# A change to a kernel

A Trainium2 kernel in raw Bass for eight cores. Each change is traced through the code before it is run; then its result is given, and at the end why.

## The inputs

From the reference program:

~~~python
D_MODEL = 1024
BATCH = 1
SEQ = 512
DEPTH = 1
DEC_BATCH = 1
DEC_SEQ = 32
PAST_LEN = 1024
CHUNK = 64
EPS = 1e-6
H_A = 8
Q_LORA = 384
KV_LORA = 256
NOPE = 64
ROPE = 32
V_A = 64
ROPE_THETA = 10000.0
Q_BLOCK = 128
MLA_SCALE = (NOPE + ROPE) ** -0.5
H_B = 8
DH_B = 64
BAND_PREV = 8
BAND = (BAND_PREV + 1) * CHUNK
WINDOW_B = BAND_PREV * CHUNK
REL_CLIP = 256
BAND_SCALE = DH_B ** -0.5
PEER_HEADS = 8
N_KEYS = 128
N_EXPERTS = N_KEYS * N_KEYS
D_KEY = 256
TOPK = 16
PEER_BLOCK = 128
PLE_DIM = 256
IN_SPLITS = (Q_LORA, KV_LORA, ROPE, H_B * DH_B, H_B * DH_B, H_B * DH_B, D_MODEL, D_MODEL)
IN_COLS = sum(IN_SPLITS)
kernel_name = "hybrid_mla_band_peer_stream_step"
_drawn_inputs = setup_inputs
def setup_inputs(seed: int = 0) -> dict:
    key = jax.random.key(seed)
    ks = iter(jax.random.split(key, 40))
    nrm = lambda shape, s=1.0: jax.random.normal(next(ks), shape, jnp.float32) * s
    gain = lambda shape: 1.0 + nrm(shape, 0.05)
    wb = min(WINDOW_B, PAST_LEN)
    return {
        "x_prompt": nrm((BATCH, SEQ, D_MODEL)),
        "x_sample": nrm((DEC_BATCH, DEC_SEQ, D_MODEL)),
        "cache_latent": nrm((DEPTH, DEC_BATCH, PAST_LEN, KV_LORA)),
        "cache_krope": nrm((DEPTH, DEC_BATCH, PAST_LEN, ROPE)),
        "cache_band_k": nrm((DEPTH, DEC_BATCH, wb, H_B, DH_B)),
        "cache_band_v": nrm((DEPTH, DEC_BATCH, wb, H_B, DH_B)),
        "p_prompt": nrm((DEPTH, BATCH, SEQ, PLE_DIM)),
        "p_sample": nrm((DEPTH, DEC_BATCH, DEC_SEQ, PLE_DIM)),
        "g_mix": gain((DEPTH, D_MODEL)),
        "w_in": nrm((DEPTH, D_MODEL, IN_COLS), D_MODEL ** -0.5),
        "g_q_lora": gain((DEPTH, Q_LORA)),
        "g_kv_lora": gain((DEPTH, KV_LORA)),
        "w_uq": nrm((DEPTH, Q_LORA, H_A * (NOPE + ROPE)), Q_LORA ** -0.5),
        "w_uk": nrm((DEPTH, KV_LORA, H_A, NOPE), KV_LORA ** -0.5),
        "w_uv": nrm((DEPTH, KV_LORA, H_A, V_A), KV_LORA ** -0.5),
        "rel_bias": nrm((DEPTH, H_B, 2 * REL_CLIP + 1), 0.1),
        "w_a_proj": nrm((DEPTH, H_A * V_A, D_MODEL), (H_A * V_A) ** -0.5),
        "w_b_proj": nrm((DEPTH, H_B * DH_B, D_MODEL), (H_B * DH_B) ** -0.5),
        "w_out": nrm((DEPTH, D_MODEL, D_MODEL), D_MODEL ** -0.5),
        "g_ffn": gain((DEPTH, D_MODEL)),
        "w_query": nrm((DEPTH, D_MODEL, PEER_HEADS * D_KEY), D_MODEL ** -0.5),
        "sub_keys": nrm((DEPTH, PEER_HEADS, 2, N_KEYS, D_KEY // 2), (D_KEY // 2) ** -0.5),
        "expert_u": nrm((DEPTH, N_EXPERTS, D_MODEL), D_MODEL ** -0.5),
        "expert_v": nrm((DEPTH, N_EXPERTS, D_MODEL), 0.5),
        "g_ple": gain((DEPTH, D_MODEL)),
        "w_ple_gate": nrm((DEPTH, D_MODEL, D_MODEL), D_MODEL ** -0.5),
        "w_ple_proj": nrm((DEPTH, PLE_DIM, D_MODEL), PLE_DIM ** -0.5),
        "g_final": gain((D_MODEL,)),
    }
def setup_inputs(seed=0):
    import zlib
    import numpy as np
    out = dict(_drawn_inputs(seed))
    spreads = {}
    factors = {'g_q_lora': 4.268, 'rel_bias': 3.13, 'g_ple': 6.317}
    for name, (base, spread) in spreads.items():
        noise = np.random.default_rng([zlib.crc32(name.encode()), seed]).standard_normal(out[name].shape)
        drawn = base * np.exp(spread * noise) if base else spread * noise
        out[name] = __import__('jax').numpy.asarray(drawn.astype(out[name].dtype))
    for name, factor in factors.items():
        out[name] = (out[name] * factor).astype(out[name].dtype)
    return out
~~~

## The kernel

This version passes the check below. Parts that the changes do not touch are left out, as marked.

~~~python
from contextlib import ExitStack
import numpy as np
import concourse.bass as bass
from concourse import mybir
F32 = mybir.dt.float32
F32R = mybir.dt.float32r
U32 = mybir.dt.uint32
ALU = mybir.AluOpType
ACT = mybir.ActivationFunctionType
AXX = mybir.AxisListType.X
AXXY = mybir.AxisListType.XY
CORES = 8
P = 128
D = 1024
KD = D // P
SEQ, SAMP, PAST = 512, 32, 1024
T = SEQ + SAMP
H2 = T // 2
CH = SEQ // CORES
OS = SAMP // CORES
R = CH + OS
OWN = SEQ - CH
QL, KVL, NOPE, ROPE = 384, 256, 64, 32
HEADS, PAIRS = 8, 4
NQ, NC = QL // P, KVL // P
LATW = KVL + 2 * ROPE
LATU = KVL + ROPE
LATQ = LATU // 4
MLA_SCALE = float(NOPE + ROPE) ** -0.5
BAND_SCALE = 0.125
WIN = 512
# ... lines 32 to 36 left out
REMOVED = -3e38
EPS = 1e-6
TT = 5
KB = PAST // P + 1
NK = 128
TOPK = 16
BUFS = 6
SLOTS, SLOT = 5, 4096
# ... lines 45 to 59 stand in the diff
GATE_PARTS = (slice(0, 352), slice(352, HALF))
# ... lines 61 to 66 stand in the diff
def pair_of(u):
    return u if u < SAMPLE_UNIT else u - 1
def schedule():
# ... lines 70 to 77 left out
    for u, first, end in ((1, 0, 8), (2, 10, 19), (3, 19, 28), (4, 30, 44)):
        for j in range(ROUTE_PARTS):
            beside[first + j * (end - first) // ROUTE_PARTS].append(("part", u, j))
    first = items.index((SAMPLE_UNIT + 1, 0))
# ... lines 82 to 94 left out
def accumulate(nc, out, pairs):
    n = len(pairs)
    for j, (lhs, rhs) in enumerate(pairs):
        last = nc.tensor.matmul(out, lhs, rhs, start=j == 0, stop=j == n - 1)
    return last
def layer(nc, d):
    with ExitStack() as outer:
        named = {}
        def S(name):
            if name not in named:
                named[name] = outer.enter_context(nc.semaphore(name))
            return named[name]
        def sb(c, name, shape, dtype=F32):
            return c.enter_context(nc.sbuf_tensor(name, shape, dtype))
        ps = outer.enter_context(nc.psum_tensor("banks", [P, 8, 512], F32))
        with ExitStack() as c:
            ring = sb(c, "ring", [P, SLOTS, SLOT])
        ring_low = sb(outer, "ring_low", [P, SLOTS, SLOT], F32R)
        const = sb(outer, "const", [P, C_END])
# ... lines 114 to 118 left out
        with ExitStack() as c:
            h_low = sb(c, "h_low", [P, KD, T], F32R)
            with ExitStack() as first:
# ... lines 122 to 125 left out
                cq_square = sb(first, "cq_square", [P, NQ, R])
                cq_rstd = sb(first, "cq_rstd", [P, R])
                cqT = sb(first, "cqT", [P, NQ, R])
# ... lines 129 to 135 left out
            hn = sb(c, "hn", [P, KD, R])
# ... lines 137 to 141 left out
            lat = sb(c, "lat", [P, TT, LATU])
# ... lines 143 to 167 left out
                probT = sb(late, "probT", [P, 4, SEQ])
                probTS = sb(late, "probTS", [P, KB, SR])
                oS = sb(late, "oS", [P, 512])
                oL = sb(late, "oL", [P, NC, HEADS, R])
            def in_place(tile, shape, letters):
                flat = tile.rearrange(f"p {letters} -> p ({letters})") if letters else tile
                return flat[:, 0:shape[0] * shape[1]].rearrange("p (c t) -> p c t", c=shape[0])
            mergedT, xgT = in_place(cT[:, :, :], (KD, R), "f k"), in_place(qlP[:, :, :, :], (KD, R), "f h t")
            oAT, oBT = in_place(mask[:, :], (PAIRS, R), ""), in_place(krT[:, :], (PAIRS, R), "")
            h_high = sb(c, "h_high", [P, KD, T], F32R)
            w_high = sb(c, "w_high", [P, KD, 512], F32R)
        with ExitStack() as c:
            ple1 = sb(c, "ple1", [P, KD, HALF])
            qT = sb(c, "qT", [P, PAIRS, 2, P])
            x_square = sb(c, "x_square", [P, KD, R])
            qTS = sb(c, "qTS", [P, 2, HEADS * 36])
            score = sb(c, "score", [P, 2, NK])
            top = sb(c, "top", [P, 2, TOPK])
            at = sb(c, "at", [P, 2, TOPK], U32)
            atf = sb(c, "atf", [P, 2, TOPK])
            cand = sb(c, "cand", [P, TOPK * TOPK])
            best = sb(c, "best", [P, TOPK])
            where = sb(c, "where", [P, TOPK], U32)
            part = sb(c, "part", [P, 2, TOPK], U32)
            partf = sb(c, "partf", [P, 2, TOPK])
            hit = sb(c, "hit", [P, 2, TOPK, TOPK])
            rest, left = hit[:, 0, :, :].rearrange("p (s a) b -> p s (a b)", s=2), hit[:, 1, :, :].rearrange("p a b -> p (a b)")
            pick = sb(c, "pick", [P, 2, TOPK])
            pickf = sb(c, "pickf", [P, TOPK])
            total = sb(c, "total", [P, 2])
            idx = sb(c, "idx", [P, PAIRS + 1, TOPK], U32)
# ... lines 199 to 212 left out
            buf = sb(c, "expert_rows", [P, BUFS, 2 * D])
            rep = sb(c, "hf_rep", [P, D])
            repS = sb(c, "hf_repS", [P, D])
# ... lines 216 to 221 stand in the diff
            square2, y2 = buf[:, 0, 0:HALF], gate2
            gate_sample = repS
        def slot_in(name):
            before = [n for n, s in PANELS[1:] if s == SLOT_OF[name]]
            return S(f"slot_in{SLOT_OF[name]}"), 16 * (before.index(name) + 1)
        def panel(name, k, n, first=0):
            return ring[:, SLOT_OF[name], first:first + k * n].rearrange("p (k n) -> p k n", k=k)
        latw = panel("latent", KD, LATU)
        x_in = [panel(name, 2, T, first) for name, first in X_SLOTS]
        uqn, uqr = panel("up", NQ, 512), panel("up", NQ, 512, 1536)
# ... lines 232 to 234 left out
        bias = panel("uv_bias", PAIRS, SEQ, 1024)
        bcK, bcV = panel("band_cache", PAIRS, WIN), panel("band_cache", 4, 512, 2048)
        ple_gate = [panel("ple0", KD, HALF), ple1]
# ... lines 238 to 244 stand in the diff
            return x_in[c // 2][:, c % 2, :]
        def squared(c):
            return square[:, c if c < 2 else 1 + (c - 1) % 3, :]
        B_AT = [(b, slice(j * R, (j + 1) * R)) for b, n in ((2, 4), (3, 2), (4, 2)) for j in range(n)]
        OUT_AT = [(b, slice(j * R, (j + 1) * R)) for b, n in ((6, 4), (7, 2), (0, 1), (1, 1)) for j in range(n)]
        def columns(bank, n, width=R):
# ... lines 251 to 259 left out
        with nc.Block("layer") as block:
            @block.sync
            def _(sp):
                def load(tile, name, sem):
                    sp.dma_start(tile, d[name]).then_inc(S(sem), 16)
                def load_panel(name):
                    before = [n for n, s in PANELS if s == SLOT_OF[name]]
                    if name != before[0]:
                        for sem, value in USED[before[before.index(name) - 1]]:
                            sp.wait_ge(S(sem), value)
                    width = 3072 if name == "uv_bias" else d[name].shape[1]
                    sp.dma_start(ring[:, SLOT_OF[name], 0:width], d[name][:, 0:width]).then_inc(slot_in(name)[0], 16)
                load(gain[:, :], "gains", "gain_in")
                latent_rows = d["latent"].rearrange("p (c n) -> p c n", c=KD)
                for i in range(4):
# ... lines 275 to 282 stand in the diff
                load(gkv[:, :], "gkv", "rope_in")
                sp.wait_ge(S("squared"), KD)
                sp.wait_ge(S("high_ready"), KD)
                sp.wait_ge(S("tail_ready"), KD)
                sp.wait_ge(S("low_ready"), KD)
# ... lines 288 to 291 left out
                sp.dma_start(xT[:, :, :], d["xT"][:, :, OWN:OWN + R]).then_inc(S("tables_in"), 16)
# ... lines 293 to 301 left out
                sp.dma_start(d["o_latent"][CH:R, :], lat[0:OS, 4, 0:KVL]).then_inc(S("own_out"), 16)
                sp.wait_ge(S("krope_ready"), 1)
                sp.dma_start(d["o_krope"][0:CH, :], kr4[CH:P, 3, 0:ROPE]).then_inc(S("own_out"), 16)
                sp.dma_start(d["o_krope"][CH:R, :], kr4[0:OS, 4, 0:ROPE]).then_inc(S("own_out"), 16)
                sp.dma_start(d["o_kept"], d["band_kept"]).then_inc(S("results_out"), 16)
                for name in ("mla_cache", "uv_bias", "band_cache", "a_proj"):
                    load_panel(name)
                sp.wait_ge(S("bandK_in"), 2 * PAIRS)
                sp.dma_start(d["o_bk"], bandK[:, :, OWN:OWN + R]).then_inc(S("own_out"), 16)
                sp.wait_ge(S("bandV_in"), TT + 3)
# ... lines 312 to 330 stand in the diff
                for n in range(2):
                    sp.dma_start(d["o_y"][0:CH, HALF * n:HALF * (n + 1)], y2[CH * n:CH * (n + 1), :]).then_inc(S("results_out"), 16)
                sp.wait_ge(S("results_out"), 64)
            @block.gpsimd
            def _(pool):
                nc.gpsimd.memset(lat[:, 4, :], 0.0).then_inc(S("pool_step"), 1)
                nc.gpsimd.memset(qbS[:, :], 0.0).then_inc(S("pool_step"), 1)
                pool.wait_ge(S("pool_step"), 2)
                nc.gpsimd.memset(block_of[:, :], 0.0).then_inc(S("pool_step"), 1)
                pool.wait_ge(S("pool_step"), 3)
# ... lines 341 to 344 left out
                pool.wait_ge(S("pool_step"), 8)
                nc.gpsimd.memset(biasS[:, :], 0.0).then_inc(S("pool_step"), 1)
                pool.wait_ge(S("pool_step"), 9)
                pool.wait_ge(S("gain_in"), 16)
                for c in range(KD):
                    pool.wait_ge(S(f"x_in{c // 2}"), 32)
                    nc.gpsimd.tensor_scalar(h_tail[:, c, :], x_of(c)[:, OWN:T], gain[:, G_MIX + c:G_MIX + c + 1], None, ALU.mult
                                            ).then_inc(S("tail_ready"), 1)
                for n, name in ((2, "bk"), (4, "bv")):
# ... lines 354 to 361 stand in the diff
                                        ALU.mult).then_inc(S("pool_step"), 1)
                pool.wait_ge(S("hfT_in"), KD)
                pool.wait_ge(S("own_out"), 16 * 7)
                nc.gpsimd.memset(qTS[:, :, :], 0.0).then_inc(S("pool_step"), 1)
                nc.gpsimd.tensor_copy(spread[:, :, :].rearrange("p c (a t) -> p c a t", t=OS),
                                      hfT[:, :, CH:R].unsqueeze(2).to_broadcast([P, KD, SR, OS])).then_inc(S("pool_step"), 1)
                uv_halves = d["uv"].rearrange("e (h d) -> (e h) d", h=2)
                def gather_half(i, half, sem):
                    nc.gpsimd.indirect_dma_start(buf[:, i % BUFS, D * half:D * (half + 1)], None, uv_halves,
                                                 bass.IndirectOffsetOnAxis(idx_half[:, half, i - whole:i - whole + 1], 0)
                                                 ).then_inc(S(sem), 16)
                whole = len(items) - SPLIT
# ... lines 374 to 380 stand in the diff
                        continue
                    which = idxS[:, k:k + 1] if u == SAMPLE_UNIT else idx[:, u, k:k + 1]
                    nc.gpsimd.indirect_dma_start(buf[:, i % BUFS, :], None, d["uv"],
# ... lines 384 to 387 left out
            def _(pe):
                def await_panel(name):
# ... lines 390 to 395 stand in the diff
                    for t in range(TT - 1):
                        nc.tensor.matmul(ps[:, 2 + t, 0:LATU], h_high[:, c, t * P:(t + 1) * P], lat_high[:, c, :],
                                         start=c == 0, stop=False)
                    pe.wait_ge(S("low_ready"), c + 1)
# ... lines 400 to 423 left out
                def two_tiles(bank, at, w, col, rows, start, stop):
                    for n in range(2):
# ... lines 426 to 460 stand in the diff
                    if t == 0:
                        pe.wait_ge(S("bandK_in"), 2 * PAIRS)
                        pe.wait_ge(S("high_ready"), KD + 4)
                    for c in range(KD):
                        nc.tensor.matmul(out, h_high[:, c, rows], w_high[:, c, :], start=c == 0, stop=False)
# ... lines 466 to 474 stand in the diff
                def sample_values():
                    await_panel("bv")
                    pe.wait_ge(S("bandK_in"), 2 * PAIRS - 1)
                    w = panel("bv", KD, 512)
                    for c in range(KD):
                        for a in range(4):
# ... lines 481 to 511 stand in the diff
                for f in range(NC):
                    for j in range(PAIRS):
                        for hh in range(2):
                            r = slice(64 * hh, 64 * hh + 64)
                            last = nc.tensor.matmul(ps[:, (6, 7, 2, 3)[2 * f + hh], j * R:(j + 1) * R],
# ... lines 517 to 527 stand in the diff
                pe.wait_ge(S("qlS_in"), 4)
                for f in range(NC):
                    for t in range(4):
# ... lines 531 to 533 left out
                for f in range(NC):
                    turned(ps[:, 7, f * SAMP:(f + 1) * SAMP], lat[0:SAMP, 4, f * P:(f + 1) * P], SAMP)
                turned(ps[:, 7, NC * SAMP:(NC + 1) * SAMP], kr4[0:SAMP, 4, :], SAMP).then_inc(S("c_turned"), 1)
# ... lines 537 to 548 stand in the diff
                for j in range(PAIRS):
                    two = slice(2 * j, 2 * j + 2)
                    for f in range(NC):
# ... lines 552 to 688 left out
                await_panel("b_proj")
                pe.wait_ge(S("oB_in"), 1)
                pe.wait_ge(S("oBS_in"), 2)
                w = panel("b_proj", PAIRS, D)
                for m in range(KD):
                    for p in range(PAIRS):
# ... lines 695 to 703 stand in the diff
                            pe.wait_ge(S("merged"), 1 + max(0, c // 2 - 1))
                        last = two_tiles(*OUT_AT[m], w[m // 4][:, c, :], (m % 4) * P, mergedT[:, c, :], c == 0, c == KD - 1)
                    if m in (3, 5, 6, 7):
                        last.then_inc(S("out_out"), 1)
                def sample_turned(out, tile):
                    return nc.tensor.transpose(out, tile, const[sr, C_IDENT + CH:C_IDENT + R])
                def rows_in(sample):
                    if not sample:
                        pe.wait_ge(S("x_ready"), 4)
                    for c in range(KD // 2):
                        for n in range(2):
                            if sample:
                                out, rows = ps[sr, 4 + n, c * P:(c + 1) * P], xT[:, 4 * n + c, CH:R]
                            else:
                                out, rows = ps[64 * n:64 * n + 64, 0, c * P:(c + 1) * P], xT[:, 4 * n + c, 0:CH]
# ... lines 719 to 864 left out
            def _(act):
# ... lines 866 to 868 left out
                def done(ins):
                    count[0] += 1
                    ins.then_inc(S("scalar_step"), 1)
                def after():
                    act.wait_ge(S("scalar_step"), count[0])
# ... lines 874 to 883 left out
                for i in range(4):
                    act.wait_ge(S(f"x_in{i}"), 32)
                    for c in (2 * i, 2 * i + 1):
                        nc.scalar.activation(h_high[:, c, :], x_of(c), ACT.Copy, scale=gain[:, G_MIX + c:G_MIX + c + 1]
                                             ).then_inc(S("high_ready"), 1)
                        if c % 2 == 0 and c > 0:
                            nc.scalar.activation(lat_high[:, c:c + 2, :], latw[:, c:c + 2, :], ACT.Copy
                                                 ).then_inc(S("lat_high_ready"), 1)
                    for c in (2 * i, 2 * i + 1):
# ... lines 893 to 900 stand in the diff
                    root(rstd[:, i, :], ps[:, (0, 7)[i], 0:H2], D, "rooted")
                root(rcol[:, 0:TT], ps[:, 7, 300:300 + TT], D, "rooted")
                act.wait_ge(S("pool_step"), 1)
                act.wait_ge(S("inverted"), 1)
                for t in range(TT):
# ... lines 906 to 909 left out
                    else:
                        for a in range(4):
                            r = slice(32 * a, 32 * a + SAMP)
                            part = nc.scalar.activation(lat[0:SAMP, t, LATQ * a:LATQ * (a + 1)], ps[r, 2 + t, 0:LATQ], ACT.Copy,
# ... lines 914 to 979 left out
                def band_softmax(j):
                    act.wait_ge(*((S("band_peaked"), j + 1) if j < PAIRS else (S("sample_peaked"), 2)))
                    tile, shift, total = ((prob[:, j, :], small[:, 24 + j:25 + j], small[:, 32 + j:33 + j]) if j < PAIRS else
# ... lines 983 to 1078 left out
            def _(dve):
                tensor_tensor, tensor_scalar, tensor_copy = nc.vector.tensor_tensor, nc.vector.tensor_scalar, nc.vector.tensor_copy
                count = [0]
                def done(ins):
                    count[0] += 1
                    ins.then_inc(S("vector_step"), 1)
                def after():
                    dve.wait_ge(S("vector_step"), count[0])
# ... lines 1087 to 1095 left out
                for c in range(KD):
                    dve.wait_ge(S("high_ready"), c + 1)
                    nc.vector.scalar_tensor_tensor(h_low[:, c, :], x_of(c), gain[:, G_MIX + c:G_MIX + c + 1],
                                                   h_high[:, c, :].bitcast(F32), ALU.mult, ALU.subtract
                                                   ).then_inc(S("low_ready"), 1)
                    if c % 2 == 0:
                        dve.wait_ge(S("lat_high_ready" if c > 1 else "lat_first_ready"), max(1, c // 2))
                        tensor_tensor(lat_low[:, c:c + 2, :], latw[:, c:c + 2, :], lat_high[:, c:c + 2, :].bitcast(F32),
                                      ALU.subtract).then_inc(S("lat_low_ready"), 1)
                    if c >= 2:
# ... lines 1106 to 1116 stand in the diff
                                  ).then_inc(S("bandK_in"), 1)
                values_low("bk", 1)
                dve.wait_ge(S("rooted"), 3)
                nc.vector.reciprocal(rcol[:, 0:TT], rcol[:, 0:TT]).then_inc(S("inverted"), 1)
                nc.vector.reciprocal(rstd[:, 1, :], rstd[:, 1, :]).then_inc(S("inverted"), 1)
                dve.wait_ge(S("inverted"), 2)
                dve.wait_ge(S("tail_ready"), KD)
                tensor_tensor(hn[:, :, :], h_tail[:, :, 0:R], rstd[:, 1, OWN - H2:OWN - H2 + R].unsqueeze(1).to_broadcast([P, KD, R]),
                              ALU.mult).then_inc(S("hn_ready"), 1)
# ... lines 1126 to 1136 left out
                half = ROPE // 2
# ... lines 1138 to 1167 left out
                for i in (1, 3):
                    dve.wait_ge(S("qlat_out"), i + 1)
                    for tile, cols, sem in ((qlP, slice(0, CH), "qlP_in"), (qlS, slice(CH, R), "qlS_in")):
# ... lines 1171 to 1174 left out
                dve.wait_ge(S("pool_step"), 2)
                for hh in range(2):
                    r = slice(64 * hh, 64 * hh + 64)
# ... lines 1178 to 1188 stand in the diff
                done(nc.vector.tensor_reduce(same_row[:, 0:SR], const[:, C_IDENT:C_IDENT + P].rearrange("p (a r) -> p r a", a=4),
                                             AXX, ALU.add))
                after()
# ... lines 1192 to 1302 left out
                for n, (first, end) in enumerate(((0, 4), (4, 6), (6, KD))):
                    rows = slice(first, end)
# ... lines 1305 to 1314 left out
                for n, (first, end) in enumerate(((0, 4), (4, 6), (6, 7), (7, KD))):
                    rows = slice(first, end)
                    tensor_tensor(xT[:, rows, :], xT[:, rows, :], columns((6, 7, 0, 1)[n], end - first), ALU.add
                                  ).then_inc(S("x_ready"), 1)
                def sixteen(lists):
# ... lines 1320 to 1330 left out
                    yield
                    after()
                    for value, spare, tops, index in lists:
# ... lines 1334 to 1339 stand in the diff
                    dve.wait_ge(S("score_in"), u + 1)
                    yield from sixteen([(score[r, s, :], rest[r, s, :], top[r, s, :], at[r, s, :]) for s in range(2)])
                    tensor_copy(atf[r], at[r]).then_inc(S("score_free"), 1)
                    done(tensor_tensor(cand[r, :].rearrange("p (a b) -> p a b", a=TOPK),
                                       top[r, 0, :].unsqueeze(2).to_broadcast([n, TOPK, TOPK]),
# ... lines 1345 to 1350 stand in the diff
                    done(tensor_copy(total[r, 1:2], best[r, 0:1]))
                    yield
                    after()
                    done(tensor_copy(partf[r], part[r]))
                    tensor_scalar(best[r, :], best[r, :], total[r, 1:2], None, ALU.subtract).then_inc(S("exp_wanted"), 1)
# ... lines 1356 to 1375 left out
                        tensor_copy(idx[r, u, :], pick[r, 0, :]).then_inc(S("idx_ready"), 1)
# ... lines 1377 to 1498 left out
def kernel(**inputs):
# ... lines 1500 to 1512 left out
    every["cq"] = tiled(w_in[:, :o[1]])
# ... lines 1514 to 1521 left out
    lat = v["cache_latent"][0, 0]
    every["mla_cache"] = np.concatenate([tiled(np.ascontiguousarray(lat.T)), tiled(lat)], 1)
    every["cache_krT"] = np.tile(v["cache_krope"][0, 0].T, (4, 1))
    every["a_proj"], every["b_proj"] = tiled(v["w_a_proj"][0]), tiled(v["w_b_proj"][0])
# ... lines 1526 to 1534 left out
    bk, bv = v["cache_band_k"][0, 0].reshape(WIN, 512), v["cache_band_v"][0, 0].reshape(WIN, 512)
    every["band_cache"] = np.concatenate([tiled(np.ascontiguousarray(bk.T)), tiled(bv)], 1)
# ... lines 1537 to 1541 left out
    const = np.zeros((P, C_END), np.float32)
# ... lines 1543 to 1554 left out
    half = ROPE // 2
# ... lines 1556 to 1563 left out
    for core in range(CORES):
# ... lines 1565 to 1567 left out
        rows = np.concatenate([own, ownS])
# ... lines 1569 to 1588 left out
        m["uv_bias"] = np.concatenate([tiled(v["w_uv"][0].reshape(KVL, HEADS * 64)), bias, biasS], 1)
# ... lines 1590 to 1611 left out
~~~

## The check

Each version is built for the chip and then run in the instruction-level simulator with its race detector on. The run must end, and the outputs must be finite and agree with the reference within bounds. A version can fail by a data race, a semaphore race, a deadlock, NaN or inf, wrong values, a read of memory that it has not written, or a refusal by the build. The simulator fills memory that was never written with NaN and refuses most reads of bytes that still belong to an earlier tile.

## Change 1, to the kernel above

~~~diff
--- before.py
+++ after.py
@@ -45,15 +45,15 @@
 C_IDENT, C_ONES, C_IOTA, C_PAIR, C_PAIRS, C_EPS, C_END = 0, 128, 256, 272, 400, 404, 405
 G_MIX, G_Q, G_PLE, G_FFN, G_END = 0, 8, 11, 19, 27
 PANELS = [("latent", 1), ("bk", 3), ("cq", 2), ("gate0", 4), ("up", 0), ("gate1", 1), ("bq", 2), ("gate2", 4), ("gate3", 1),
-          ("bv", 0), ("mla_cache", 2), ("uv_bias", 4), ("band_cache", 3), ("a_proj", 1), ("b_proj", 0), ("out0", 2),
-          ("out1", 4), ("query0", 1), ("query1", 3), ("query2", 0), ("query3", 2), ("ple0", 4)]
+          ("bv", 0), ("mla_cache", 2), ("uv_bias", 4), ("band_cache", 3), ("a_proj", 1), ("b_proj", 0), ("out1", 2),
+          ("query0", 4), ("query1", 3), ("query2", 1), ("query3", 0), ("ple0", 2)]
 SLOT_OF = dict(PANELS)
 X_SLOTS = [("up", 0), ("up", 2 * T), ("up", 4 * T), ("latent", KD * LATU)]
 USED = {"latent": [("lat_out", 5), ("squared", KD)], "cq": [("cq_out", 1)], "gate0": [("gate_out", 1)], "up": [("qlat_out", 4)],
         "gate1": [("gate_out", 2)], "bq": [("bq_out", 1)], "gate2": [("gate_out", 3)], "gate3": [("gate_out", 4)],
         "bk": [("bandK_out", 2 * PAIRS)], "bv": [("bandV_out", TT)], "mla_cache": [("sample_mixed", 1)],
         "uv_bias": [("oA_out", 1), ("biased", 5)], "band_cache": [("sample_mixed", 2)], "a_proj": [("a_out", 2)],
-        "b_proj": [("b_out", 3)], "out0": [("out_out", 4)], "out1": [("out_out", 4)], }
+        "b_proj": [("b_out", 3)], "out1": [("out_out", 4)], }
 UNITS = PAIRS + 1
 SAMPLE_UNIT = 2
 HALF = D // 2
@@ -61,6 +61,7 @@
 ROUTE_PARTS = 16
 EXP_PART = 10
 SAMPLE_STEPS = 9
+WARM = 16
 SPLIT = 2
 def picks_of(u):
     return SR * TOPK // P if u == SAMPLE_UNIT else TOPK
@@ -216,6 +217,7 @@
             keys = sb(c, "keys", [P, 2 * HEADS, NK])
             ple_proj = sb(c, "ple_proj", [P, 2, D])
             spread = y_sample[:, :].rearrange("p (c t) -> p c t", c=KD)
+            out_first = ple1
             spent = qT[:, :, :, :].rearrange("p j s r -> p (j s r)")
             value2 = hfT[:, :, :].rearrange("p c t -> p (c t)")[:, 0:HALF]
             hpT, gate2 = spent[:, 0:HALF].rearrange("p (c t) -> p c t", c=KD), spent[:, HALF:2 * HALF]
@@ -238,7 +240,7 @@
         steps = schedule()
         items = [s[1:] for s in steps if s[0] == "pick"]
         sr = slice(CH, R)
-        W_CUT = KD // 2
+        W_CUT, POOL_CUT = KD // 2, KD - 2
         def low(name):
             return ring_low[:, SLOT_OF[name], 0:KD * 512].rearrange("p (k n) -> p k n", k=KD)
         def x_of(c):
@@ -275,8 +277,11 @@
                     sp.dma_start(x_in[i], d["xT"][:, 2 * i:2 * i + 2, :]).then_inc(S(f"x_in{i}"), 16)
                     cut = slice(2 * i, 2 * i + 2)
                     sp.dma_start(latw[:, cut, :], latent_rows[:, cut, 0:LATU]).then_inc(S(f"x_in{i}"), 16)
+                half = W_CUT * 512
+                sp.dma_start(ring[:, SLOT_OF["bk"], 0:half], d["bk"][:, 0:half]).then_inc(S("bk_first_in"), 16)
                 load(const[:, :], "consts", "const_in")
-                for name in ("bk", "cq", "gate0"):
+                sp.dma_start(ring[:, SLOT_OF["bk"], half:2 * half], d["bk"][:, half:2 * half]).then_inc(slot_in("bk")[0], 16)
+                for name in ("cq", "gate0"):
                     load_panel(name)
                 load(rope_k[:, :, :], "rope_k", "rope_in")
                 load(rope_q[:, :], "rope_q", "rope_in")
@@ -312,19 +317,21 @@
                 sp.dma_start(d["o_bv"][0:CH, :], bandV[CH:P, 3, :]).then_inc(S("own_out"), 16)
                 sp.dma_start(d["o_bv"][CH:R, :], bandV[0:OS, 4, :]).then_inc(S("own_out"), 16)
                 load_panel("b_proj")
-                load(ple1[:, :, :], "ple1", "last_in")
+                sp.dma_start(out_first[:, :, :].rearrange("p k n -> p (k n)"), d["out0"]).then_inc(S("out_first_in"), 16)
                 load(keys[:, :, :], "keys", "ffn_in")
                 load(ple_proj[:, :, :], "ple_proj", "last_in")
-                for name in ("out0", "out1", "query0"):
+                for name in ("out1", "query0"):
                     load_panel(name)
                 sp.wait_ge(S("prob_turned"), 2 * PAIRS)
                 sp.wait_ge(S("own_out"), 16 * 7)
-                load_panel("query1")
+                for name in ("query1", "query2", "query3"):
+                    load_panel(name)
+                sp.wait_ge(S("query_out"), 1)
+                load_panel("ple0")
+                load(ple1[:, :, :], "ple1", "last_in")
                 load(g_fin[:, :], "g_fin", "last_in")
                 load(pT[:, :, :], "pT", "last_in")
                 load(g_fin2[:, :], "g_fin2", "last_in")
-                for name in ("query2", "query3", "ple0"):
-                    load_panel(name)
                 sp.wait_ge(S("sample_y_ready"), 1)
                 sp.dma_start(d["o_y"][sr, :], y_sample[sr, :]).then_inc(S("results_out"), 16)
                 sp.wait_ge(S("y_ready"), 1)
@@ -354,8 +361,8 @@
                     pool.wait_ge(S("high_ready"), KD + n)
                     if name == "bv":
                         pool.wait_ge(S("bandV_out"), 1)
-                    nc.gpsimd.tensor_tensor(low(name)[:, W_CUT:KD, :], panel(name, KD, 512)[:, W_CUT:KD, :],
-                                            w_high[:, W_CUT:KD, :].bitcast(F32), ALU.subtract).then_inc(S("tail_ready"), 1)
+                    nc.gpsimd.tensor_tensor(low(name)[:, POOL_CUT:KD, :], panel(name, KD, 512)[:, POOL_CUT:KD, :],
+                                            w_high[:, POOL_CUT:KD, :].bitcast(F32), ALU.subtract).then_inc(S("tail_ready"), 1)
                 pool.wait_ge(S("tables_in"), 16 * 3)
                 pool.wait_ge(S("bandV_out"), TT)
                 nc.gpsimd.tensor_tensor(xgT[:, :, :], xT[:, :, :], gain[:, G_FFN:G_FFN + KD].unsqueeze(2).to_broadcast([P, KD, R]),
@@ -374,7 +381,9 @@
                 for i, (u, k) in enumerate(items):
                     if i >= BUFS:
                         pool.wait_ge(S("expert_used"), i - BUFS + 1)
-                    if k == 0:
+                    if (u, k) == (0, 0):
+                        pool.wait_ge(S("first_idx"), 1)
+                    if k == (8 if u == 0 else 0):
                         pool.wait_ge(S("idx_ready"), u + 1)
                     if i >= whole:
                         gather_half(i, 0, f"expert_in{i % BUFS}")
@@ -390,6 +399,9 @@
                     pe.wait_ge(*slot_in(name))
                 def turned(out, tile, n):
                     return nc.tensor.transpose(out, tile, const[0:n, C_IDENT:C_IDENT + n])
+                pe.wait_ge(S("pool_step"), 1)
+                for _ in range(WARM):
+                    nc.tensor.matmul(ps[:, 1, 0:P], lat[:, 4, 0:P], lat[:, 4, P:2 * P], start=True, stop=True)
                 for c in range(KD):
                     pe.wait_ge(S("lat_high_ready" if c > 1 else "lat_first_ready"), max(1, c // 2))
                     pe.wait_ge(S("high_ready"), c + 1)
@@ -426,35 +438,53 @@
                         last = nc.tensor.matmul(ps[64 * n:64 * n + 64, bank, at], w[:, col + 64 * n:col + 64 * n + 64], rows,
                                                 start=start, stop=stop)
                     return last
+                def column_out(bank, w, rows, m, first=0):
+                    for c in range(rows.shape[1]):
+                        last = two_tiles(bank, slice(m * R, (m + 1) * R), w[:, c, :], first + m * P, rows[:, c, :],
+                                         c == 0, c == rows.shape[1] - 1)
+                    return last
                 def columns_out(bank, w, rows, n, first=0):
                     for m in range(n):
-                        for c in range(rows.shape[1]):
-                            last = two_tiles(bank, slice(m * R, (m + 1) * R), w[:, c, :], first + m * P, rows[:, c, :],
-                                             c == 0, c == rows.shape[1] - 1)
+                        last = column_out(bank, w, rows, m, first)
                     return last
-                def band_keys(i):
-                    if i == 0:
-                        pe.wait_ge(S("high_ready"), KD + 2)
-                    if i == 1:
-                        pe.wait_ge(S("rooted"), 2)
-                    if i >= 2:
-                        pe.wait_ge(S("bandK_in"), i - 1)
+                def band_keys(i, n):
                     b, half = i // 2, i % 2
                     out, f, t = ps[:, 1 - half, 0:H2], slice(b * P, (b + 1) * P), halves(half)
-                    for c in range(KD):
-                        nc.tensor.matmul(out, w_high[:, c, f], h_high[:, c, t], start=c == 0, stop=False)
-                    for c in range(KD):
-                        nc.tensor.matmul(out, w_high[:, c, f], h_low[:, c, t], start=False, stop=False)
-                    for c in range(KD):
-                        if i == 0 and c == 0:
-                            pe.wait_ge(S("low_ready"), KD + 1)
-                        if i == 0 and c == W_CUT:
-                            pe.wait_ge(S("tail_ready"), KD + 1)
-                        last = nc.tensor.matmul(out, low("bk")[:, c, f], h_high[:, c, t], start=False, stop=c == KD - 1)
-                    last.then_inc(S("bandK_out"), 1)
-                def gate_columns(i, bank):
-                    await_panel(f"gate{i}")
-                    columns_out(bank, panel(f"gate{i}", KD, 512), hn, 4).then_inc(S("gate_out"), 1)
+                    if n == 0:
+                        if i == 0:
+                            pe.wait_ge(S("high_ready"), KD + 2)
+                        if i == 1:
+                            pe.wait_ge(S("rooted"), 2)
+                        if i >= 2:
+                            pe.wait_ge(S("bandK_in"), i - 1)
+                        for c in range(KD):
+                            nc.tensor.matmul(out, w_high[:, c, f], h_high[:, c, t], start=c == 0, stop=False)
+                    if n == 1:
+                        for c in range(KD):
+                            nc.tensor.matmul(out, w_high[:, c, f], h_low[:, c, t], start=False, stop=False)
+                    if n == 2:
+                        for c in range(KD):
+                            if i == 0 and c in (0, W_CUT):
+                                pe.wait_ge(S("low_ready"), KD + (1 if c == 0 else 2))
+                            if i == 0 and c == POOL_CUT:
+                                pe.wait_ge(S("tail_ready"), KD + 1)
+                            last = nc.tensor.matmul(out, low("bk")[:, c, f], h_high[:, c, t], start=False, stop=c == KD - 1)
+                        last.then_inc(S("bandK_out"), 1)
+                def keys_beside(i, bank, w, rows, n, between=None):
+                    for m in range(n):
+                        if m < 3:
+                            band_keys(i, m)
+                        if m == 1 and between:
+                            between()
+                        if m == 0:
+                            yield
+                        last = column_out(bank, w, rows, m)
+                    yield last
+                def gate_beside(i, gate, bank, between=None):
+                    by = keys_beside(i, bank, panel(f"gate{gate}", KD, 512), hn, 4, between)
+                    next(by)
+                    await_panel(f"gate{gate}")
+                    next(by).then_inc(S("gate_out"), 1)
                 def band_values(t):
                     rows, out = slice(t * P, (t + 1) * P), ps[:, t % 2, :]
                     pe.wait_ge(S("bandV_in"), 4 + max(0, t - 1))
@@ -466,9 +496,9 @@
                     for c in range(KD):
                         nc.tensor.matmul(out, h_low[:, c, rows], w_high[:, c, :], start=False, stop=False)
                     for c in range(KD):
-                        if t == 0 and c == 0:
-                            pe.wait_ge(S("low_ready"), KD + 2)
-                        if t == 0 and c == W_CUT:
+                        if t == 0 and c in (0, W_CUT):
+                            pe.wait_ge(S("low_ready"), KD + (3 if c == 0 else 4))
+                        if t == 0 and c == POOL_CUT:
                             pe.wait_ge(S("tail_ready"), KD + 2)
                         last = nc.tensor.matmul(out, h_high[:, c, rows], low("bv")[:, c, :], start=False, stop=c == KD - 1)
                     last.then_inc(S("bandV_out"), 1)
@@ -481,31 +511,33 @@
                             last = nc.tensor.matmul(ps[32 * a:32 * a + SAMP, 1, 0:P], h_tail[:, c, SEQ - OWN:T - OWN],
                                                     w[:, c, a * P:(a + 1) * P], start=c == 0, stop=c == KD - 1)
                     last.then_inc(S("bandV_out"), 1)
-                band_keys(0)
-                band_keys(1)
+                for n in range(3):
+                    band_keys(0, n)
+                by = keys_beside(1, 7, panel("cq", KD, QL), hn, NQ)
+                next(by)
                 await_panel("cq")
                 pe.wait_ge(S("hn_ready"), 1)
                 pe.wait_ge(S("rooted"), 3)
-                columns_out(7, panel("cq", KD, QL), hn, NQ).then_inc(S("cq_out"), 1)
-                band_keys(2)
-                pe.wait_ge(S("cq_squared"), 1)
-                accumulate(nc, ps[:, 7, NQ * R:(NQ + 1) * R], [(const[:, C_ONES:C_ONES + P], cq_square[:, m, :]) for m in range(NQ)]
-                           ).then_inc(S("cq_out"), 1)
+                next(by).then_inc(S("cq_out"), 1)
+                def cq_squares():
+                    pe.wait_ge(S("cq_squared"), 1)
+                    accumulate(nc, ps[:, 7, NQ * R:(NQ + 1) * R], [(const[:, C_ONES:C_ONES + P], cq_square[:, m, :]) for m in range(NQ)]
+                               ).then_inc(S("cq_out"), 1)
                 pe.wait_ge(S("lat_in"), TT)
+                gate_beside(2, 0, 2, cq_squares)
                 pe.wait_ge(S("rope_in"), 16 * 3)
                 for i in range(2):
                     for a in range(4):
                         last = nc.tensor.matmul(ps[32 * a:32 * a + ROPE, 6, i * R:(i + 1) * R], rope_q[:, ROPE * i:ROPE * (i + 1)],
                                                 const[0:R, C_IDENT:C_IDENT + R], start=True, stop=True)
                 last.then_inc(S("rope_turned"), 1)
-                band_keys(3)
-                gate_columns(0, 2)
+                by = keys_beside(3, 3, uqn, cqT, PAIRS)
+                next(by)
                 await_panel("up")
                 pe.wait_ge(S("cqT_in"), NQ)
-                columns_out(3, uqn, cqT, PAIRS).then_inc(S("uq_out"), 1)
+                next(by).then_inc(S("uq_out"), 1)
                 columns_out(4, uqr, cqT, 4).then_inc(S("uq_out"), 1)
-                band_keys(4)
-                gate_columns(1, 5)
+                gate_beside(4, 1, 5)
                 pe.wait_ge(S("qnT_in"), 1)
                 pe.wait_ge(S("rope_turned"), 2)
                 pe.wait_ge(S("gate_in"), 1)
@@ -517,11 +549,11 @@
                                                     ukT[r, j, f * P:(f + 1) * P], qnT[r, j, :], start=True, stop=True)
                             if j == PAIRS - 1:
                                 last.then_inc(S("qlat_out"), 1)
-                band_keys(5)
+                by = keys_beside(5, 4, panel("bq", KD, 512), hn, 4)
+                next(by)
                 await_panel("bq")
                 pe.wait_ge(S("qrope_ready"), 1)
-                columns_out(4, panel("bq", KD, 512), hn, 4).then_inc(S("bq_out"), 1)
-                band_keys(6)
+                next(by).then_inc(S("bq_out"), 1)
                 pe.wait_ge(S("latent_ready"), TT)
                 pe.wait_ge(S("gate_in"), 2)
                 pe.wait_ge(S("qlP_in"), 4)
@@ -537,12 +569,11 @@
                 for t in range(4):
                     last = turned(ps[:, 2, t * P:(t + 1) * P], kr4[:, t, :], P)
                 last.then_inc(S("c_turned"), 1)
-                gate_columns(2, 3)
-                band_keys(7)
-                sample_values()
+                gate_beside(6, 2, 3)
                 pe.wait_ge(S("qbT_in"), 1)
                 pe.wait_ge(S("qbS_in"), 2)
-                gate_columns(3, 4)
+                gate_beside(7, 3, 4)
+                sample_values()
                 MLA_BANK = (5, 6, 7, 2)
                 pe.wait_ge(S("cT_in"), 3)
                 pe.wait_ge(S("cTs_in"), 2)
@@ -695,9 +726,9 @@
                         last = two_tiles(*B_AT[m], w[:, p, :], m * P, oBT[:, p, :], p == 0, p == PAIRS - 1)
                     if m in (3, 5, 7):
                         last.then_inc(S("b_out"), 1)
-                await_panel("out0")
+                pe.wait_ge(S("out_first_in"), 16)
                 await_panel("out1")
-                w = [panel(f"out{n}", KD, 512) for n in range(2)]
+                w = [out_first, panel("out1", KD, 512)]
                 for m in range(KD):
                     for c in range(KD):
                         if m == 0 and c in (0, 4, 6):
@@ -893,8 +924,8 @@
                         if c >= 4:
                             act.wait_ge(S("squares_added"), c - 3)
                         nc.scalar.activation(squared(c), x_of(c), ACT.Square).then_inc(S("squared"), 1)
-                act.wait_ge(*slot_in("bk"))
                 for cut in (slice(0, W_CUT), slice(W_CUT, KD)):
+                    act.wait_ge(*((S("bk_first_in"), 16) if cut.start == 0 else slot_in("bk")))
                     nc.scalar.activation(w_high[:, cut, :], panel("bk", KD, 512)[:, cut, :], ACT.Copy).then_inc(S("high_ready"), 1)
                 for n, i in enumerate((1, 0)):
                     act.wait_ge(S("summed"), n + 1)
@@ -1106,11 +1137,12 @@
                         add_square(c - 1)
                 add_square(KD - 1)
                 def values_low(name, n):
-                    dve.wait_ge(S("high_ready"), KD + n)
                     if name == "bv":
                         dve.wait_ge(S("bandV_out"), 1)
-                    tensor_tensor(low(name)[:, 0:W_CUT, :], panel(name, KD, 512)[:, 0:W_CUT, :], w_high[:, 0:W_CUT, :].bitcast(F32),
-                                  ALU.subtract).then_inc(S("low_ready"), 1)
+                    for m, cut in enumerate((slice(0, W_CUT), slice(W_CUT, POOL_CUT))):
+                        dve.wait_ge(S("high_ready"), KD + n + m)
+                        tensor_tensor(low(name)[:, cut, :], panel(name, KD, 512)[:, cut, :], w_high[:, cut, :].bitcast(F32),
+                                      ALU.subtract).then_inc(S("low_ready"), 1)
                 def band_key(i):
                     dve.wait_ge(S("bandK_out"), i + 1)
                     tensor_tensor(bandK[:, i // 2, halves(i % 2)], ps[:, 1 - i % 2, 0:H2], rstd[:, i % 2, :], ALU.mult
@@ -1178,11 +1210,11 @@
                     tensor_scalar(qbS[r, :].rearrange("p (a x) -> p a x", x=40)[:, :, OS * hh:OS * (hh + 1)],
                                   ps[r, 4, 0:PAIRS * R].rearrange("p (a t) -> p a t", a=PAIRS)[:, :, CH:R], BAND_SCALE, None, ALU.mult
                                   ).then_inc(S("qbS_in"), 1)
-                band_key(6)
                 dve.wait_ge(S("c_turned"), 3)
                 dve.wait_ge(S("tables_in"), 16 * 3)
                 tensor_copy(cTs[:, :, :], columns(7, NC, SAMP)).then_inc(S("cTs_in"), 1)
                 tensor_copy(krS[:, PAST:MLAK], ps[:, 7, NC * SAMP:(NC + 1) * SAMP]).then_inc(S("cTs_in"), 1)
+                band_key(6)
                 band_key(7)
                 values_low("bv", 3)
                 dve.wait_ge(S("const_in"), 16)
@@ -1334,6 +1366,54 @@
                         done(nc.vector.max_index(index[:, 8:16], tops[:, 8:16], spare))
                     yield
                     after()
+                def eight(first):
+                    ks = slice(first, first + 8)
+                    done(tensor_scalar(part[:, 0, ks], where[:, ks], 4, None, ALU.logical_shift_right))
+                    done(tensor_scalar(part[:, 1, ks], where[:, ks], TOPK - 1, None, ALU.bitwise_and))
+                    after()
+                    done(tensor_copy(partf[:, :, ks], part[:, :, ks]))
+                    yield
+                    after()
+                    done(tensor_tensor(hit[:, :, ks, :], partf[:, :, ks].unsqueeze(3).to_broadcast([P, 2, 8, TOPK]),
+                                       const[:, C_IOTA:C_IOTA + TOPK].unsqueeze(1).unsqueeze(1).to_broadcast([P, 2, 8, TOPK]),
+                                       ALU.is_equal))
+                    dve.wait_ge(S("score_free"), 1)
+                    after()
+                    done(tensor_tensor(hit[:, :, ks, :], hit[:, :, ks, :], atf[:, :, :].unsqueeze(2).to_broadcast([P, 2, 8, TOPK]),
+                                       ALU.mult))
+                    yield
+                    after()
+                    done(nc.vector.tensor_reduce(pick[:, :, ks], hit[:, :, ks, :], AXX, ALU.add))
+                    yield
+                    after()
+                    done(nc.vector.scalar_tensor_tensor(pick[:, 0, ks], pick[:, 0, ks], float(NK), pick[:, 1, ks], ALU.mult, ALU.add))
+                    after()
+                    tensor_copy(idx[:, 0, ks], pick[:, 0, ks]).then_inc(S("first_idx" if first == 0 else "idx_ready"), 1)
+                def by_eights():
+                    done(nc.vector.max(best[:, 0:8], cand[:, :]))
+                    after()
+                    done(nc.vector.max_index(where[:, 0:8], best[:, 0:8], cand[:, :]))
+                    after()
+                    yield from eight(0)
+                    yield
+                    done(nc.vector.match_replace(left[:, :], best[:, 0:8], cand[:, :], REMOVED))
+                    after()
+                    done(nc.vector.max(best[:, 8:16], left[:, :]))
+                    done(tensor_copy(total[:, 1:2], best[:, 0:1]))
+                    yield
+                    after()
+                    done(nc.vector.max_index(where[:, 8:16], best[:, 8:16], left[:, :]))
+                    after()
+                    tensor_scalar(best[:, :], best[:, :], total[:, 1:2], None, ALU.subtract).then_inc(S("exp_wanted"), 1)
+                    yield
+                    after()
+                    yield from eight(8)
+                    yield
+                    dve.wait_ge(S("exp_done"), 1)
+                    done(nc.vector.reciprocal(total[:, 0:1], total[:, 0:1]))
+                    after()
+                    done(tensor_scalar(g[:, 0, :], pickf[:, :], total[:, 0:1], None, ALU.mult))
+                    yield
                 def route(u):
                     n = routed_rows(u)
                     r = slice(0, n)
@@ -1345,6 +1425,9 @@
                                        top[r, 1, :].unsqueeze(1).to_broadcast([n, TOPK, TOPK]), ALU.add))
                     yield
                     after()
+                    if u == 0:
+                        yield from by_eights()
+                        return
                     yield from sixteen([(cand[r, :], left[r, :], best[r, :], where[r, :])])
                     done(tensor_scalar(part[r, 0, :], where[r, :], 4, None, ALU.logical_shift_right))
                     done(tensor_scalar(part[r, 1, :], where[r, :], TOPK - 1, None, ALU.bitwise_and))
~~~

### Trace

**Step 1. Hunks in order.**
- PANELS and USED: `out0` leaves the ring, and `out1`, `query0`, `query2`, `query3` and `ple0` change slot.
- `WARM = 16`; `out_first = ple1`; `POOL_CUT = KD - 2 = 6`.
- SP: `bk` is loaded in halves (`bk_first_in`, then slot_in3). `out0` goes to `out_first`. `ple1` goes later, behind `query_out` 1.
- Pool: the low part covers 6:8 only. Gathers wait on `first_idx`, then on `idx_ready`.
- PE: warm matmuls in bank 1; keys split in three and interleaved with projections; `low_ready` targets changed; `cq_squares` and `sample_values` moved; output weights read from `out_first`.
- ACT: waits for `bk` by half.
- DVE: `values_low` in two pieces; `band_key(6)` moved after the cTs copies; `eight` and `by_eights` for unit 0.

**Step 2. Do the ring slots stay protected?**
- `out1` is in slot 2, behind cq, bq, mla_cache. Its load waits `sample_mixed` 1, and its consumer waits slot_in2 at 64.
- `query0` in slot 4 waits `oA_out` 1 and `biased` 5.
- `query1` in slot 3 waits `sample_mixed` 2.
- `query2` in slot 1 follows a_proj and waits `a_out` 2.
- `query3` in slot 0 follows b_proj and waits `b_out` 3.
- `ple0` in slot 2 follows out1 and waits `out_out` 4, which the remaining `"out1"` entry of USED holds.

Each predecessor has an entry, so no KeyError arises. SP's load order agrees with the counts in `slot_in`.

**Step 3. The split `bk` load.** `half = 4*512 = 2048`, and the two DMAs cover 0:2048 and 2048:4096, the full SLOT. ACT waits `bk_first_in` for planes 0:4 and slot_in3 at 16 for planes 4:8. Each semaphore has its own DMA in flight, so partial increments cannot mix. ACT adds `high_ready` 9, then 10.

**Step 4. Low halves.** The low tile overlays the panel in place, so an overwrite must follow ACT's read.
- DVE for bk: m=0 waits 9 and writes planes 0:4; m=1 waits 10 and writes planes 4:6.
- Pool waits 10 and writes 6:8.
- PE for `bk`: c=0 waits `low_ready` 9, c=4 waits 10, c=6 waits `tail_ready` 9.
- For `bv`, DVE waits `high_ready` 11 and 12 and posts `low_ready` 11 and 12. PE waits 11, 12, and `tail_ready` 10.

All eight planes are covered once. Both writers wait `bandV_out` 1 for `bv`, so `sample_values` has finished with the raw panel.

**Step 5. Warm matmuls.** `lat[:, 4, 0:P]` and `lat[:, 4, P:2 * P]` lie within LATU=288. Pool's first memset fills that row, and PE waits `pool_step` 1. ACT writes the row only after later PE matmuls; matmuls complete in program order. Bank 1 is next used by `band_keys(0, 0)`, the same engine, with `start=True`. Printed early readers use banks 0, 7 and 2 to 6. No conflict shows.

**Step 6. The generator by hand.** `keys_beside(1, 7, ..., 3)` runs key part 0, yields, then column 0, key part 1, column 1, key part 2, column 2, and yields the last matmul. With n=4, column 3 follows. All three parts always run. The key group stays open in bank 0 or 1 while columns use 7, 2, 3, 5, 4, 3, 4. The Trainium skill's "PSUM" page says a first matmul clears only its own bank and the quadrants it writes, so the open key sum survives. `cq_squares` sits in bank 7, apart from key 2 (bank 1) and gate 0 (bank 2).

**Step 7. Bank reuse.**
- Gate 0 in bank 2 follows `lat_in` TT. cq in bank 7 follows `rooted` 3. qlat into bank 2 follows `gate_in` 1.
- bq in bank 4 follows `qrope_ready`, and gate 3 in bank 4 follows `qbT_in` 1 and `qbS_in` 2.
- Gate 2 in bank 3 follows `qlP_in` and `qlS_in` at 4.
- `sample_values` in bank 1 waits `bandK_in` 7, that is key 6 read out. `band_values(0)` takes bank 0 after `bandK_in` 8.

**Step 8. Can the new order deadlock?** Key 6 now comes after the `c_turned` increments. DVE's old `band_key(6)` before `dve.wait_ge(S("c_turned"), 3)` would not block PE's turns, and it now comes after the copies anyway. Gate 6's keys need `bandK_in` 5; keys 7 need 6, both below key 6. PE reaches `sample_values` needing 7, which DVE gives from `bandK_out` 7. DVE then meets `bandK_out` 8 and `bandV_out` 1. This tail closes.

Earlier, `bandK_out` 3 now comes after `cq_squared`, `bandK_out` 4 after `cqT_in`, and `bandK_out` 6 after `qrope_ready`. A DVE that reads key 3 before producing `cqT_in`, or key 5 before producing `qrope_ready`, would stall. DVE lines 1126 to 1174 are left out, so this stays open.

**Step 9. `out_first`.** `ple1` is [P, 8, 512], and the `out0` load writes all 4096 elements at the point where `ple1` was loaded before. PE waits `out_first_in` 16. The overwrite follows `query_out` 1, which by its name comes after the output matmuls on PE; the increment is left out. All four query panels are requested before that wait, so SP does not starve the query stage. `last_in` still receives five loads. A `last_in` wait ahead of the first query would hang, and none is printed.

**Step 10. Unit 0 routing, first eight.** `where[0:8]` and `best[0:8]` come from intact `cand`. Parts, partf, hit, pick follow, each behind `after()`. Shapes are [P,2,8,1], [P,1,1,16] and [P,2,1,16] against [P,2,8,16]; all broadcast, with three free dims. Does `left`, an overlay of `hit[:, 1]`, clash? The reduce has completed before `match_replace` rewrites all 256 elements of `left` from `cand`.

**Step 11. Second eight.** The max of `left` writes `best[8:16]` while the `total` copy reads `best[0]`, disjoint. `max_index` completes before `best` is reduced by the maximum, and before `hit[:, :, 8:16]` is overwritten. `exp_wanted`, `exp_done`, the reciprocal and `g` match one exp for unit 0. Both index halves use `pick0*128 + pick1`.

**Step 12. Gathers.** Item (0,0) waits `first_idx` 1, and items (0,0) to (0,7) read columns 0 to 7. Item (0,8) waits `idx_ready` 1, incremented only by `eight(8)`. Unit 1 at k=0 waits 2. Counts per unit are unchanged.

**Step 13. Weighing.** No printed line yields a fault. The riskiest new access is the reload of `ple1` over `out_first`, closed by `sp.wait_ge(S("query_out"), 1)`. The remaining doubt is a hang through the unseen DVE key order or an early `last_in` wait. The forecast is that this version will pass.

Verdict before the run: it passes the check (chance of passing: 77 in 100).

### Result

The version passed the check. It also gave the right result on a Trainium2 chip.

## Why change 1 passed

A near version failed with a data race:

~~~text
RaceCondition: Single-core race (core 0)
WRITE(out_first) without proper synchronization with prior op WRITE(probT) which is Activation instruction #74, but this WRITE is only synchronized with Activation instructions through #73. The current op is SDMA packets on HWDGE queue of SP (qSPDynamicHW) engines 0,1,2,3,4,5,6,7,8,9,10,11,12,13,14,15 (#44 on engine 0).
Prior Instruction I-2803 : ACT Activation wait:S[prob_turned]>=1 out=[dt.float32@probT_set:[[2048, 128], [512, 4], [1, 128]]] in=[dt.float32@banks_set+2560:[[4096, 128], [1, 512]], 0, 1, 0] func=ActivationFunctionType.Copy  update:S[probT_even_in]++1
[cut]
~~~

From that version to this one:

~~~diff
--- before.py
+++ after.py
@@ -176,8 +176,6 @@
             mergedT, xgT = in_place(cT[:, :, :], (KD, R), "f k"), in_place(qlP[:, :, :, :], (KD, R), "f h t")
             oAT, oBT = in_place(mask[:, :], (PAIRS, R), ""), in_place(krT[:, :], (PAIRS, R), "")
-            with ExitStack() as first:
-                w_high = sb(first, "w_high", [P, KD, 512], F32R)
-            out_first = sb(c, "out_first", [P, KD, 512])
             h_high = sb(c, "h_high", [P, KD, T], F32R)
+            w_high = sb(c, "w_high", [P, KD, 512], F32R)
         with ExitStack() as c:
             ple1 = sb(c, "ple1", [P, KD, HALF])
@@ -220,4 +218,5 @@
             ple_proj = sb(c, "ple_proj", [P, 2, D])
             spread = y_sample[:, :].rearrange("p (c t) -> p c t", c=KD)
+            out_first = ple1
             spent = qT[:, :, :, :].rearrange("p j s r -> p (j s r)")
             value2 = hfT[:, :, :].rearrange("p c t -> p (c t)")[:, 0:HALF]
@@ -321,5 +320,4 @@
                 sp.dma_start(out_first[:, :, :].rearrange("p k n -> p (k n)"), d["out0"]).then_inc(S("out_first_in"), 16)
                 load(keys[:, :, :], "keys", "ffn_in")
-                load(ple1[:, :, :], "ple1", "last_in")
                 load(ple_proj[:, :, :], "ple_proj", "last_in")
                 for name in ("out1", "query0"):
@@ -327,12 +325,12 @@
                 sp.wait_ge(S("prob_turned"), 2 * PAIRS)
                 sp.wait_ge(S("own_out"), 16 * 7)
-                load_panel("query1")
-                load_panel("query2")
+                for name in ("query1", "query2", "query3"):
+                    load_panel(name)
                 sp.wait_ge(S("query_out"), 1)
+                load_panel("ple0")
+                load(ple1[:, :, :], "ple1", "last_in")
                 load(g_fin[:, :], "g_fin", "last_in")
                 load(pT[:, :, :], "pT", "last_in")
                 load(g_fin2[:, :], "g_fin2", "last_in")
-                for name in ("query3", "ple0"):
-                    load_panel(name)
                 sp.wait_ge(S("sample_y_ready"), 1)
                 sp.dma_start(d["o_y"][sr, :], y_sample[sr, :]).then_inc(S("results_out"), 16)
~~~

The riskiest edit is using one buffer for `out0` and then `ple1`. Two points keep it right.

First, `out_first = ple1` puts the early load in bytes where the earlier kernel already loaded `ple1` at this point. `ple1` opens its stack as `h_low` opens the other, so it likely covers `h_low` (16384 of 17408 bytes per partition). SP has passed `sp.wait_ge(S("bandV_in"), TT + 3)` by then, after the `h_low` matmuls.

The near version gave `out_first` its own allocation, made after the stack that held `w_high` had closed, so it reused the bytes of `w_high`. The message shows that those bytes overlapped `probT`. The load preceded `sp.wait_ge(S("prob_turned"), 2 * PAIRS)`, so ACT instruction #74 (I-2803) could still be writing there; SP was ordered only through #73. The passing version leaves the load before that wait and changes the bytes.

Second, the real `ple1` load must follow every read of `out0`. `load_panel("ple0")` comes first and, through `"out1": [("out_out", 4)]`, waits for four increments, the last at m = 7. The Trainium skill's "TensorE" page says matmuls complete in program order, so all reads are over. The race rule comes from the message, the second order from the code and that page.

The trace in hindsight. The forecast was right. Step 9, with step 2, decided it, though neither asked which earlier buffers lie under `ple1`; "where `ple1` was loaded before" leans on the earlier kernel, and the near version shows that this address was the real risk. Steps 9 and 13 close the reload by `query_out` 1, whose increment is not printed. The printed closure is `out_out` 4, reached through `load_panel("ple0")`, which step 2 found but did not carry over. Step 8 left the DVE key order open and step 9 an early `last_in` wait; both rested on left-out lines, and the completed run settles that neither hangs.

To carry over. When a prefetch gets a new or shared buffer, check which earlier tiles occupy its bytes and whether the issuing queue has waited for their last access. When the buffer is refilled, find the wait that covers its last reader, including waits inside a helper called just before.
